# A change to a kernel

A Trainium2 kernel in raw Bass. Each change is traced through the code before it is run; then its result is given, and at the end why.

## The inputs

From the reference program:

~~~python
D_MODEL = 1024
BATCH = 1
SEQ = 256
DEPTH = 1
MLA_HEADS = 8
MLA_Q_RANK = 384
MLA_KV_RANK = 256
MLA_NOPE = 64
MLA_ROPE = 32
MLA_V = 64
ROPE_BASE = 10000.0
DIFF_HEADS = 4
DIFF_D = 64
IN_SPLITS = (MLA_Q_RANK, MLA_KV_RANK, MLA_ROPE,
             2 * DIFF_HEADS * DIFF_D, 2 * DIFF_HEADS * DIFF_D, DIFF_HEADS * 2 * DIFF_D)
IN_WIDTH = sum(IN_SPLITS)
IN_OFFSETS = tuple(int(v) for v in np.cumsum(IN_SPLITS)[:-1])
REL_BUCKETS = 32
REL_MAX_DIST = 128
MEM_LEN = 256
MEM_HEADS = 4
MEM_HEAD_DIM = D_MODEL // MEM_HEADS
D_FF = 2816
Q_BLOCK = 128
ALPHA = (2.0 * DEPTH) ** 0.25
BETA = (8.0 * DEPTH) ** -0.25
LN_EPS = 1e-5
RMS_EPS = 1e-6
DEPTH_2 = 2
HEAD_DIM = 64
N_HEADS = D_MODEL // HEAD_DIM
HEADS_A = (N_HEADS * 3) // 8
HEADS_B = N_HEADS // 4
HEADS_C = N_HEADS - HEADS_A - HEADS_B
D_A = HEADS_A * HEAD_DIM
D_B = HEADS_B * HEAD_DIM
D_C = HEADS_C * HEAD_DIM
D_MIX = D_A + D_B + D_C
D_PROJ = 2 * D_A + 2 * D_B + 3 * D_C
CONV_A_WIDTH = 31
CONV_C_WIDTH = 3
def setup_inputs(seed=0):
    out = dict(first_inputs(seed))
    for name, value in second_inputs(seed + 1).items():
        if name != "x":
            out[name + "_2"] = value
    for name, value in third_inputs(seed + 2).items():
        if name != "x":
            out[name + "_3"] = value
    return out
def setup_inputs(seed=0):
    import zlib
    import numpy as np
    out = dict(_drawn_inputs(seed))
    spreads = {}
    factors = {'q_norm_g': 8.0,
     'kv_norm_g': 8.0,
     'lam_q1': 3.017,
     'lam_k1': 4.56,
     'lam_q2': 2.973,
     'lam_k2': 4.108,
     'diff_norm_g': 3.338,
     'b_gate': 4.084,
     'norm1_g_3': 8.0,
     'q_norm_g_3': 8.0,
     'k_norm_g_3': 8.0,
     'conv_b_3': 8.0,
     'd_skip_3': 200.0,
     'ssd_norm_g_3': 8.0,
     'norm2_g_3': 8.0,
     'w_peer_q_3': 3.755,
     'peer_keys1_3': 3.769,
     'peer_keys2_3': 3.819,
     'peer_u_3': 4.098,
     'peer_v_3': 3.735}
    for name, (base, spread) in spreads.items():
        noise = np.random.default_rng([zlib.crc32(name.encode()), seed]).standard_normal(out[name].shape)
        drawn = base * np.exp(spread * noise) if base else spread * noise
        out[name] = __import__('jax').numpy.asarray(drawn.astype(out[name].dtype))
    for name, factor in factors.items():
        out[name] = (out[name] * factor).astype(out[name].dtype)
    return out
~~~

## The kernel

This version passes the check below. Parts that the changes do not touch are left out, as marked.

~~~python
import math
from contextlib import ExitStack
import numpy as np
import concourse.bass as bass
from concourse import mybir
from concourse.alu_op_type import AluOpType as ALU
F32 = mybir.dt.float32
F32R = mybir.dt.float32r
U32 = mybir.dt.uint32
ACT = mybir.ActivationFunctionType
AX = mybir.AxisListType
P = 128
D = 1024
SEQ = 256
NT = SEQ // P
KD = D // P
F = 2816
NF = F // P
RING = 4
PAIRS = 3
SLOT = 1024
LOOP = 12
HALF = 512
ALPHA = 2.0 ** 0.25
LN_EPS = 1e-5
RMS_EPS = 1e-6
# ... lines 27 to 37 left out
NKEY = 128
class Stage:
    def __init__(self, kind, slot, tile, cols, ends, split, widths=(), nk=0):
        self.kind, self.slot, self.tile, self.cols, self.split = kind, slot, tile, cols, split
        self.widths, self.nk, self.nslot, self.ntile = widths, nk, len(cols), len(ends)
        self.ends = [slot + e for e in ends]
# ... lines 44 to 48 left out
    slot = tile = 0
    def add(name, kind, cols, ends, split, **more):
        nonlocal slot, tile
        stages[name] = Stage(kind, slot, tile, cols, ends, split, **more)
        slot, tile = slot + len(cols), tile + len(ends)
    def tok(name, nk, widths, split=True):
# ... lines 55 to 63 left out
    def feat(name, ntile, split=True):
# ... lines 65 to 100 left out
    for st in stages.values():
# ... lines 102 to 106 left out
    end = slot
# ... lines 108 to 112 left out
STAGES, NSLOT, COLS, ORDER, RUN_END = plan()
# ... lines 114 to 135 left out
def down_slot(f, n, per):
    return per * n - 1 if f == n - 1 else per * (f + 1) + (1 if per == 3 else 0)
# ... lines 138 to 141 left out
        slot, c0 = s.slot, 0
# ... lines 143 to 277 left out
def build(nc, wstream, rows, mixrow, cols, diag, consts, relb, keys, x_tok, xT_in, memT_in, ws, out, tbuf):
    ctx = ExitStack()
    with ctx:
        def sb(name, shape, dt=F32):
            return ctx.enter_context(nc.sbuf_tensor(name, shape, dt))
        sems = {}
        def S(name):
            if name not in sems:
                sems[name] = ctx.enter_context(nc.semaphore(name))
            return sems[name]
        ring = sb("ring", [P, RING, SLOT])
        res = sb("res", [P, NT, D])
        wpair = sb("wpair", [P, 2, PAIRS, SLOT], F32R)
        xpair = sb("xpair", [P, 2, KD, SEQ], F32R)
        hpair = sb("hpair", [P, 2, 2, SEQ], F32R)
        arena = sb("arena", [P, 32768])
# ... lines 294 to 300 stand in the diff
            n = 1
# ... lines 302 to 310 left out
        bst = st[:, 0:24].rearrange("p (t a) -> p t a", t=2)
        mv = st[:, 24:28].rearrange("p (t a) -> p t a", t=2)
        sd, rstd, ms = st[:, 28:30], st[:, 30:32], st[:, 32:34]
        lam = st[:, 34:40]
        nmax = st[:, 40:48].rearrange("p (b e) -> p b e", e=2)
        ssum = st[:, 48:56].rearrange("p (b e) -> p b e", e=2)
# ... lines 317 to 322 stand in the diff
                    eng.wait_ge(S(f"lin_out{t}"), g)
# ... lines 324 to 328 left out
        def weights(pe, s, turn=0):
            split, o = ORDER[s]
            if split:
                pe.wait_ge(S("w_lo"), o + 1 + LOOP * turn)
                return wpair[:, 0, o % PAIRS], wpair[:, 1, o % PAIRS]
            pe.wait_ge(S(f"loaded{s % RING}"), 16 * (s // RING + 1))
            return (ring[:, s % RING],)
        class Splitter:
            def __init__(self, eng, high=False):
                self.eng, self.high, self.at = eng, high, 0
                self.slots = [s for s in range(NSLOT) if ORDER[s][0]]
# ... lines 340 to 356 left out
            def cover(self, name, n=-1, more=2):
                st = STAGES[name]
                if st.split:
                    end = min(st.ends[n] + more, RUN_END[st.slot])
                    self.to(ORDER[end - 1][1] + 1)
            def begin(self, name, n=3):
                self.to(ORDER[STAGES[name].slot][1] + n)
            def step(self, n=1):
                self.to(self.at + n)
        def products(pe, out_, a, b, start, stop_, signal=None):
            terms = [(0, 0), (0, 1), (1, 0)] if len(a) == 2 else [(0, 0)]
            for n, (i, j) in enumerate(terms):
                last = n == len(terms) - 1
                mm = pe.matmul(out_, a[i], b[j], start=start and n == 0, stop=stop_ and last)
                if last and signal is not None:
                    mm.then_inc(S(signal), 1)
                else:
                    release(mm)
        def part(w, c):
            return [a[:, c] for a in w]
        def bank(g, t):
            return psum[:, 2 * (g % 2) + t, :]
        held = []
        def hold(slot):
            held.append(slot)
# ... lines 382 to 385 left out
            def __init__(self, eng, name):
                self.eng, self.sem, self.n = eng, S(name), 0
            def mark(self, ins):
                ins.then_inc(self.sem, 1)
                self.n += 1
            def wait(self, but=0):
                if self.n > but:
                    self.eng.wait_ge(self.sem, self.n - but)
# ... lines 394 to 397 left out
            def __init__(self):
                self.at, self.of = 0, {}
# ... lines 400 to 412 left out
        Q = groups.of
# ... lines 414 to 416 left out
        def pe_tok(pe, name, src):
            s = STAGES[name]
            slot = s.slot
            for n, w in enumerate(s.widths):
                g = s.tile + n
# ... lines 422 to 438 stand in the diff
                g = s.tile + n
                if g >= 2:
                    wait_lin(pe, g - 1)
                for t in range(2):
                    for j in range(2):
                        slot = s.slot + 4 * n + 2 * t + j
# ... lines 445 to 453 left out
        def pe_transpose(pe, name, srcs, ready=None):
            for i, group in enumerate(srcs):
                if ready is not None and i % ready[2] == 0:
                    pe.wait_ge(S(ready[0]), ready[1] + i // ready[2] + 1)
                q = Q[name] + i
                if q >= 2:
                    pe.wait_ge(S(f"tr_out{q % 2}"), q // 2)
                for j, src in enumerate(group):
                    r = src.shape[-1]
                    mm = pe.transpose(psum[0:r, 6 + q % 2, j * P:(j + 1) * P], src, ident)
                    if j == 0 and len(group) > 1:
                        release(mm)
                mm.then_inc(S("tr_done"), 1)
        def out_transpose(eng, copy, parity, name, n, dst):
            for i in range(n):
                q = Q[name] + i
                if q % 2 == parity:
                    eng.wait_ge(S("tr_done"), q + 1)
                    to, frm = dst(i, psum[:, 6 + q % 2, :])
                    copy(to, frm).then_inc(S(f"tr_out{parity}"), 1)
        def pairs(src, n=KD):
            return [[src[:, t, c * P:(c + 1) * P] for c in range(c0, min(c0 + 2, n)) for t in range(NT)]
                    for c0 in range(0, n, 2)]
        def into(dst, n=KD):
            def f(i, b):
                m = min(2, n - 2 * i)
                return dst[:, 2 * i:2 * i + m, :], b[:, 0:m * SEQ].rearrange("p (c s) -> p c s", c=m)
# ... lines 481 to 511 stand in the diff
            n, per = (NKEY, 2) if peer else (NF, 3)
            f0 = FT0[name]
            def up(f, i=0):
                if f + f0 >= 2:
                    pe.wait_ge(S("hid_out"), f0 + f - 1 + (LOOP // per) * i)
                b = psum[:, 4 + (f0 + f) % 2, :]
                for j in range(per - 1):
                    slot = s.slot + up_slot(f, n, per) + j
                    w = weights(pe, slot, i)
                    for k in range(KD):
                        x_part(pe, k)
                        products(pe, b[:, j * SEQ:(j + 1) * SEQ], part(w, slice(k * P, (k + 1) * P)),
                                 [xpair[:, a, k, :] for a in (0, 1)], k == 0, k == KD - 1,
                                 "hid_done" if j == per - 2 and k == KD - 1 else None)
                    hold(slot)
            def down(f, i=0):
                slot = s.slot + down_slot(f, n, per)
                w = weights(pe, slot, i)
                if f == 0:
                    wait_lin(pe, s.tile)
                pe.wait_ge(S("hid_out"), f0 + f + 1 + (LOOP // per) * i)
# ... lines 533 to 541 stand in the diff
            for f in range(head):
                up(f + 1)
                down(f)
            with pe.Fori(0, turns) as i:
# ... lines 546 to 555 stand in the diff
            return small[:, 512 + (f % 2) * SEQ:512 + (f % 2 + 1) * SEQ]
        def loop_tiles(eng, split, name, per, step):
            n = NKEY if per == 2 else NF
            o = ORDER[STAGES[name].slot][1]
            body, head = LOOP // per, 2
            turns = (n - head - 1) // body
# ... lines 562 to 569 left out
            with eng.Fori(0, turns) as i:
                for f in range(head, head + body):
                    turn(f, i)
# ... lines 573 to 579 stand in the diff
                i = (LOOP // per) * i
                act.wait_ge(S("hid_done"), f0 + f + 1 + i)
                if f0 + f >= 2:
                    act.wait_ge(S("hid_out"), f0 + f - 1 + i)
                act.activation(gated(f0 + f), psum[:, 4 + (f0 + f) % 2, 0:SEQ],
                               ACT.Gelu if peer else ACT.Silu).then_inc(S("hid_act"), 1)
# ... lines 586 to 592 stand in the diff
                if f >= 2:
                    dve.wait_ge(S("down_done"), d0 + f - 1 + i)
# ... lines 595 to 601 left out
                dve.tensor_copy(hpair[:, 0, h % 2, :], whole(h)).then_inc(S("hid_hi"), 1)
                dve.wait_ge(S("hid_hi"), h + 1 + i)
# ... lines 604 to 672 stand in the diff
                    w = pcol[:, w0 + f * taps + k:w0 + f * taps + k + 1]
                    src = pad[:, f, k:k + SEQ]
# ... lines 675 to 683 left out
        class Attn:
            def __init__(self, name, heads, units, causal, qs, ks, vs, dv, bias, own_scale=None):
                self.u0, self.name, self.units, self.causal = U0[name], name, units, causal
                self.qs, self.ks, self.vs, self.dv, self.bias, self.scale = qs, ks, vs, dv, bias, own_scale
                self.heads = heads
            def nk(self, i):
# ... lines 690 to 803 left out
        oneh = region(21504, 512)[0:33, :]
        relx = region(22016, 8)[0:33, :]
        tsb = region(22528, 512)[0:8, :]
# ... lines 807 to 882 left out
        def tt(t):
            return slice(t * P, (t + 1) * P)
# ... lines 885 to 987 left out
        def _(pe):
# ... lines 989 to 991 left out
            def of(b, c0=0):
                return lambda k, t: [b[:, c0 + k, tt(t)]]
            x_comes("ffn0")
# ... lines 995 to 1004 stand in the diff
            pe_tok(pe, "gate", xt)
            pe.wait_ge(S("c_normed"), 1)
            pe_transpose(pe, "cq", [[cq[:, t, c * P:(c + 1) * P] for c in (0, 1) for t in range(NT)],
# ... lines 1008 to 1013 left out
            for name, src in (("q", qm), ("k", km)):
                pe_transpose(pe, name, [[src[:, t, h, :] for h in (2 * i, 2 * i + 1) for t in range(NT)]
# ... lines 1016 to 1021 stand in the diff
            pe_transpose(pe, "o", pairs(om))
            wait_tr(pe, Q["o"] + 4)
# ... lines 1024 to 1035 left out
            wait_lin(pe, STAGES["memo"].tile)
# ... lines 1037 to 1044 left out
            for l in range(2):
# ... lines 1046 to 1083 left out
                def wout(js):
                    ws_ = {j: weights(pe, st_out.slot + j)[0] for j in js}
                    for t in range(NT):
                        for n in range(2):
                            for j in js:
                                mm = pe.matmul(bank(st_out.tile + n, t), catT[:, WOUT_K[j], tt(t)],
                                               ws_[j][:, n * HALF:(n + 1) * HALF], start=(j == 0), stop=(j == KD - 1))
                                if j == KD - 1:
                                    mm.then_inc(S(f"lin_done{t}"), 1)
                                else:
# ... lines 1094 to 1100 stand in the diff
                    for f in range(3):
# ... lines 1102 to 1107 stand in the diff
                wait_tr(pe, Q[f"cata_{l}"] + 2)
                wout([5])
                wout([6, 7])
# ... lines 1111 to 1213 left out
            def spread(n, nr, first=False):
                pe.wait_ge(S("oh_ready"), nr + 1)
                pe.wait_ge(S("oh_act"), nr + 1)
                if not first:
                    pe.wait_ge(S("w_out"), nr - 3)
                for j in range(4):
                    mm = pe.matmul(psum[:, n % 4, j * P:(j + 1) * P], oh1[:, n % 2, j, :],
                                   oh2[:, n % 2, j, :].bitcast(F32), start=True, stop=True)
                mm.then_inc(S("w_done"), 1)
            wait_lin(pe, STAGES["peer"].tile)
# ... lines 1224 to 1231 left out
        def _(act):
# ... lines 1233 to 1245 left out
            for i in range(4):
                split.to(i)
                act.wait_ge(S(f"x_in{i}"), 16)
                if i == 3:
# ... lines 1250 to 1256 stand in the diff
            lin("qkd", 0, lambda n, b: copy(qkdT[:, 4 * n:4 * n + 2, :].rearrange("p c s -> p (c s)"), b))
# ... lines 1258 to 1284 left out
            act.activation(gst[:, 8:16], gst[:, 0:8], ACT.Sqrt).then_inc(S("od_sd"), 1)
            act_x(act, "o")
            split.cover("upm")
# ... lines 1288 to 1294 stand in the diff
            act_x(act, "ln2")
# ... lines 1296 to 1311 stand in the diff
                act.wait_ge(S("lin_done0"), s.tile + 1)
                copy(pf[:, 0:2, :].rearrange("p c s -> p (c s)"), bank(s.tile, 0)).then_inc(S("lin_out0"), 1)
                split.cover(f"cina{l}", more=0)
                act.wait_ge(S("lin_done0"), s.tile + 2)
                copy(pf[:, 4:6, :].rearrange("p c s -> p (c s)"), bank(s.tile + 1, 0)).then_inc(S("lin_out0"), 1)
# ... lines 1317 to 1329 left out
                act.activation(gst[:, 12:14], gst[:, 12:14], ACT.Sqrt).then_inc(S("a_sd"), 1)
                act.wait_ge(S("a_normed"), l + 1)
# ... lines 1332 to 1343 stand in the diff
                s = STAGES[name]
                for n in range(2):
                    split.cover(name, n)
                    for t in range(NT):
                        act.wait_ge(S(f"lin_done{t}"), s.tile + n + 1)
# ... lines 1349 to 1394 left out
            for n in range(4):
                split.cover("z", n)
                for t in range(NT):
                    act.wait_ge(S(f"lin_done{t}"), s.tile + n + 1)
                    act.activation(zz[:, t, n * HALF:(n + 1) * HALF], bank(s.tile + n, t), ACT.Silu)\
                        .then_inc(S(f"lin_out{t}"), 1)
            gates("gssd")
            act.wait_ge(S("y_ms"), 1)
            act.activation(grs, gst, ACT.Sqrt).then_inc(S("y_sd"), 1)
# ... lines 1404 to 1411 stand in the diff
                if n < 4:
                    split.cover("pq", n)
# ... lines 1414 to 1457 left out
        def _(dve):
# ... lines 1459 to 1461 left out
            def lin(name, t, put):
                s = STAGES[name]
                for n in range(s.ntile):
                    split.cover(name, n)
                    dve.wait_ge(S(f"lin_done{t}"), s.tile + n + 1)
                    put(n, bank(s.tile + n, t)).then_inc(S(f"lin_out{t}"), 1)
            def tr(name, n, dst):
                out_transpose(dve, copy, 1, name, n, dst)
# ... lines 1470 to 1487 stand in the diff
            dve.wait_ge(S("c_mixp"), 16)
# ... lines 1489 to 1596 left out
            for name in ("upm", "upd"):
                s = STAGES[name]
                for n in range(2):
                    split.cover(name, n)
                    for t in range(NT):
# ... lines 1602 to 1606 left out
                        else:
                            g = gate[:, t, D + n * HALF:D + (n + 1) * HALF]
                            dve.tensor_tensor(g, bank(s.tile + n, t), g, ALU.mult).then_inc(S(f"lin_out{t}"), 1)
                            dve.wait_ge(S(f"lin_out{t}"), s.tile + n + 1)
# ... lines 1611 to 1618 stand in the diff
            dve_x(dve, "ln2")
            lin("memq", 1, lambda n, b: copy(mqT[:, 4 * n + 2:4 * n + 4, :].rearrange("p c s -> p (c s)"), b))
            dve_attn(dve, chain, MEM, lambda j, o: scaled(
# ... lines 1622 to 1642 stand in the diff
                s = STAGES[f"cina{l}"]
                split.cover(f"cina{l}", 0)
                dve.wait_ge(S("lin_done1"), s.tile + 1)
                copy(pf[:, 2:4, :].rearrange("p c s -> p (c s)"), bank(s.tile, 1)).then_inc(S("lin_out1"), 1)
# ... lines 1647 to 1735 left out
                dve.nop().then_inc(S("row_used"), 1)
                dve.nop().then_inc(S("a_normed"), 1)
                if l == 0:
# ... lines 1739 to 1753 stand in the diff
            lin("qkv", 1, lambda n, b: copy(qkv[:, 1, n * HALF:(n + 1) * HALF], b))
# ... lines 1755 to 1946 left out
            for n in range(2):
                for t in range(NT):
                    c = slice(n * HALF, (n + 1) * HALF)
                    dve.wait_ge(S(f"lin_done{t}"), s.tile + n + 1)
                    dve.tensor_tensor(g3[:, t, c], bank(s.tile + n, t), g3[:, t, c], ALU.mult)\
                       .then_inc(S(f"lin_out{t}"), 1)
                    dve.wait_ge(S(f"lin_out{t}"), s.tile + n + 1)
                    chain(dve.tensor_tensor(mix3[:, t, c], mix3[:, t, c], g3[:, t, c], ALU.add))
# ... lines 1955 to 1963 stand in the diff
                chain.wait()
# ... lines 1965 to 1979 left out
            end = ORDER[s.slot + s.nslot - 1][1] + 1
# ... lines 1981 to 2070 left out
            with dve.Fori(1, SEQ // 16) as i:
                for n in range(4):
# ... lines 2073 to 2079 stand in the diff
    from concourse.bass_utils import run_bass_kernel_spmd
    x = {k: np.asarray(v) for k, v in inputs.items()}
# ... lines 2082 to 2099 left out
    tbuf = nc.dram_tensor("tbuf", (P, 8, 512), F32, kind="Internal").ap()
# ... lines 2101 to 2104 left out
~~~

## The check

Each version is built for the chip and then run in the instruction-level simulator with its race detector on. The run must end, and the outputs must be finite and agree with the reference within bounds. A version can fail by a data race, a semaphore race, a deadlock, NaN or inf, wrong values, a read of memory that it has not written, or a refusal by the build. The simulator fills memory that was never written with NaN and refuses most reads of bytes that still belong to an earlier tile.

## Change 1, to the kernel above

~~~diff
--- before.py
+++ after.py
@@ -294,7 +294,7 @@
         small = sb("small", [P, 2048])
         kc = sb("kc", [P, 384])
         pcol = sb("pcol", [P, NPC])
-        st = sb("st", [P, 100])
+        st = sb("st", [P, 112])
         psum = ctx.enter_context(nc.psum_tensor("psum", [P, 8, HALF], F32))
         ident, ut, iota = kc[:, K_ID:K_ID + P], kc[:, K_UT:K_UT + P], kc[:, K_IOTA:K_IOTA + P]
         def region(off, *dims):
@@ -317,6 +317,8 @@
         rsum = st[:, 56:64].rearrange("p (b e) -> p b e", e=2)
         gst = st[:, 64:80]
         grs = st[:, 80:96]
+        ssq = st[:, 96:100].rearrange("p (t h) -> p t h", t=2)
+        part_ms, eps_col, spare = st[:, 100:102], st[:, 102:103], st[:, 103:104]
         def wait_lin(eng, g):
             if g > 0:
                 for t in range(NT):
@@ -422,17 +424,19 @@
                 kper = s.per_slot(w)
                 if g >= 2:
                     wait_lin(pe, g - 1)
-                for k in range(s.nk):
-                    if k % kper == 0:
-                        ws_ = weights(pe, slot)
-                    x_part(pe, k)
-                    rhs = part(ws_, slice((k % kper) * w, (k % kper + 1) * w))
-                    end = k == s.nk - 1
+                for k0 in range(0, s.nk, kper):
+                    ks = range(k0, min(k0 + kper, s.nk))
+                    ws_ = weights(pe, slot)
+                    for k in ks:
+                        x_part(pe, k)
                     for t in range(NT):
-                        products(pe, bank(g, t)[:, 0:w], src(k, t), rhs, k == 0, end, f"lin_done{t}" if end else None)
-                    if end or k % kper == kper - 1:
-                        hold(slot)
-                        slot += 1
+                        for k in ks:
+                            rhs = part(ws_, slice((k - k0) * w, (k - k0 + 1) * w))
+                            end = k == s.nk - 1
+                            products(pe, bank(g, t)[:, 0:w], src(k, t), rhs, k == 0, end,
+                                     f"lin_done{t}" if end else None)
+                    hold(slot)
+                    slot += 1
         def pe_feat(pe, name, src, after=None):
             s = STAGES[name]
             for n in range(s.ntile):
@@ -481,31 +485,42 @@
             return f
         X_ORDER = ["ffn0", "ln1", "o", "mix", "ln2", "memo", "ln3", "n1_0", "mix_0", "n2_0", "n1_1", "mix_1", "n2_1", "norm1",
                    "mix3", "norm2"]
+        def quarter(i):
+            return slice(4 * (i % 2), 4 * (i % 2) + 4), tt(i // 2)
+        def x_block(name, i, a):
+            if name in NORMS:
+                f, t = quarter(i)
+                return xpair[:, a, f, t], psum[:, 6 + (Q[name] + i) % 2, :].rearrange("p (c s) -> p c s", c=4)
+            return xpair[:, a, 2 * i:2 * i + 2, :], psum[:, 6 + (Q[name] + i) % 2, :].rearrange("p (c s) -> p c s", c=2)
         def act_x(act, name):
             for i in range(4):
-                q = Q[name] + i
-                act.wait_ge(S("tr_done"), q + 1)
-                act.copy(xpair[:, 0, 2 * i:2 * i + 2, :], psum[:, 6 + q % 2, :].rearrange("p (c s) -> p c s", c=2))\
-                   .then_inc(S("x_hi"), 1)
+                act.wait_ge(S("tr_done"), Q[name] + i + 1)
+                to, frm = x_block(name, i, 0)
+                act.copy(to, frm).then_inc(S("x_hi"), 1)
+        def x_lo(dve, name, i):
+            dve.wait_ge(S("x_hi"), 4 * X_ORDER.index(name) + i + 1)
+            to, frm = x_block(name, i, 1)
+            dve.tensor_tensor(to, frm, x_block(name, i, 0)[0].bitcast(F32), ALU.subtract)\
+               .then_inc(S(f"tr_out{(Q[name] + i) % 2}"), 1)
         def dve_x(dve, name):
             for i in range(4):
-                q = Q[name] + i
-                dve.wait_ge(S("x_hi"), 4 * X_ORDER.index(name) + i + 1)
-                dve.tensor_tensor(xpair[:, 1, 2 * i:2 * i + 2, :], psum[:, 6 + q % 2, :]
-                                  .rearrange("p (c s) -> p c s", c=2), xpair[:, 0, 2 * i:2 * i + 2, :].bitcast(F32),
-                                  ALU.subtract).then_inc(S(f"tr_out{q % 2}"), 1)
+                x_lo(dve, name, i)
         fresh = []
         def x_comes(name):
             fresh.append((name, 0))
         def x_part(pe, k):
-            if fresh and k == 2 * fresh[0][1]:
-                name, i = fresh.pop()
+            if not fresh:
+                return
+            name, i = fresh[0]
+            step = 4 if name in NORMS else 2
+            if k == step * i:
                 if name == "ffn0":
                     pe.wait_ge(S("x0_lo"), i + 1)
                 else:
-                    q = Q[name] + i
+                    q = Q[name] + i + (2 if step == 4 else 0)
                     pe.wait_ge(S(f"tr_out{q % 2}"), q // 2 + 1)
-                if i < 3:
+                fresh.pop()
+                if step * (i + 1) < KD:
                     fresh.append((name, i + 1))
         def pe_ffn(pe, name, peer=False):
             s = STAGES[name]
@@ -533,9 +548,22 @@
                 for nn in range(2):
                     for t in range(NT):
                         products(pe, bank(s.tile + nn, t), [hpair[:, a, (f0 + f) % 2, tt(t)] for a in (0, 1)],
-                                 part(w, slice(nn * HALF, (nn + 1) * HALF)), f == 0, f == n - 1,
-                                 f"lin_done{t}" if f == n - 1 else "down_done" if nn + t == 2 else None)
+                                 part(w, slice(nn * HALF, (nn + 1) * HALF)), f == 0, False,
+                                 "down_done" if nn + t == 2 else None)
                 hold(slot)
+            def last_downs():
+                ws_ = []
+                for f in (n - 2, n - 1):
+                    ws_.append(weights(pe, s.slot + down_slot(f, n, per)))
+                    pe.wait_ge(S("hid_out"), f0 + f + 1)
+                for t in range(NT):
+                    for nn in range(2):
+                        for f, w in zip((n - 2, n - 1), ws_):
+                            products(pe, bank(s.tile + nn, t), [hpair[:, a, (f0 + f) % 2, tt(t)] for a in (0, 1)],
+                                     part(w, slice(nn * HALF, (nn + 1) * HALF)), False, f == n - 1,
+                                     f"lin_done{t}" if f == n - 1 else None)
+                for f in (n - 2, n - 1):
+                    hold(s.slot + down_slot(f, n, per))
             body, head = LOOP // per, 2
             turns = (n - head - 1) // body
             up(0)
@@ -546,10 +574,11 @@
                 for f in range(head, head + body):
                     up(f + 1, i)
                     down(f, i)
-            for f in range(head + turns * body, n):
-                if f + 1 < n:
-                    up(f + 1)
-                down(f)
+            for f in range(head + turns * body, n - 1):
+                up(f + 1)
+                if f < n - 2:
+                    down(f)
+            last_downs()
         def whole(f):
             return small[:, (f % 2) * SEQ:(f % 2 + 1) * SEQ]
         def gated(f):
@@ -573,7 +602,7 @@
             for f in range(head + turns * body, n):
                 turn(f)
             split.at = o + per * n
-            split.cover(name)
+            split.cover(name, more=1)
         def act_ffn(act, split, name, peer=False):
             f0, per = FT0[name], 2 if peer else 3
             def step(f, i):
@@ -586,7 +615,7 @@
             loop_tiles(act, split, name, per, step)
         def dve_ffn(dve, split, name, weight=None):
             f0, per = FT0[name], 3 if weight is None else 2
-            d0 = f0 - f0 // NF
+            d0 = f0 - 2 * (f0 // NF)
             def step(f, i):
                 i = (LOOP // per) * i
                 dve.wait_ge(S("hid_act"), f0 + f + 1 + i)
@@ -604,69 +633,127 @@
                 dve.tensor_tensor(hpair[:, 1, h % 2, :], whole(h), hpair[:, 0, h % 2, :].bitcast(F32), ALU.subtract)\
                    .then_inc(S("hid_out"), 1)
             loop_tiles(dve, split, name, per, step)
-        def dve_residual(dve, split, name, scale):
-            split.cover(name)
-            s = STAGES[name]
-            for nn in range(2):
-                g = s.tile + nn
-                for t in range(NT):
-                    dve.wait_ge(S(f"lin_done{t}"), g + 1)
-                    r = res[:, t, nn * HALF:(nn + 1) * HALF]
-                    dve.scalar_tensor_tensor(out=r, in0=bank(g, t), scalar=scale, in1=r, op0=ALU.mult,
-                                             op1=ALU.add).then_inc(S(f"lin_out{t}"), 1)
-            wait_lin(dve, s.tile + 2)
         NORMS = ["ln1", "ln2", "ln3", "ln4", "n1_0", "mix_0", "n2_0", "n1_1", "mix_1", "n2_1", "final", "norm1",
                  "norm2"]
+        RMS = [n for n in NORMS if not n.startswith("ln")]
         hn = region(26624, NT, D)
         def row_of(name):
             return par[:, ROW[name] % 2, :]
         def wait_row(eng, name):
             m = ROW[name]
             eng.wait_ge(S(f"row{m % 2}"), 16 * (m // 2 + 1))
-        def dve_norm(dve, chain, name, layer, eps, dst=None):
+        LAYER = ["ln1", "ln2", "ln3", "ln4"]
+        SOURCE = {"n2_0": "wout0", "n2_1": "wout1", "mix_0": "ffn2", "mix_1": "ffn4", "n1_1": "ffn3", "final": "ffn5",
+                  "norm2": "wo3"}
+        BEFORE = {"n1_0": "ln4", "norm1": "final"}
+        def halves(h):
+            return slice(h * HALF, (h + 1) * HALF)
+        class Rows:
+            def __init__(self, dve, chain, stage, scale):
+                self.dve, self.chain, self.s, self.scale = dve, chain, STAGES[stage], scale
+            def add(self, t, h):
+                r = res[:, t, halves(h)]
+                self.dve.wait_ge(S(f"lin_done{t}"), self.s.tile + h + 1)
+                self.dve.scalar_tensor_tensor(out=r, in0=bank(self.s.tile + h, t), scalar=self.scale, in1=r, op0=ALU.mult,
+                                              op1=ALU.add).then_inc(S(f"lin_out{t}"), 1)
+            def added(self, t, h=1):
+                self.dve.wait_ge(S(f"lin_out{t}"), self.s.tile + h + 1)
+            def stats(self, t, h):
+                self.added(t, h)
+                self.chain.mark(self.dve.bn_stats(bst[:, t, 6 * h:6 * h + 6], res[:, t, halves(h)]))
+            def spread(self, t, eps):
+                self.chain.wait()
+                self.chain(self.dve.bn_aggr(mv[:, t, :], bst[:, t, :]))
+                self.dve.tensor_scalar(ms[:, t:t + 1], mv[:, t, 1:2], eps, None, ALU.add).then_inc(S("norm_ms"), 1)
+            def rstd(self, name, t):
+                self.dve.wait_ge(S("norm_sd"), 2 * NORMS.index(name) + t + 1)
+                self.chain(self.dve.reciprocal(rstd[:, t:t + 1], sd[:, t:t + 1]))
+            def rms(self, name, t, h, dst):
+                self.dve.scalar_tensor_tensor(out=dst[:, t, halves(h)], in0=res[:, t, halves(h)],
+                                              scalar=rstd[:, t:t + 1], in1=row_of(name)[:, halves(h)], op0=ALU.mult,
+                                              op1=ALU.mult).then_inc(S("normed"), 1)
+            def layer(self, name, t, h):
+                r, row = res[:, t, halves(h)], row_of(name)
+                self.chain(self.dve.scalar_tensor_tensor(out=r, in0=r, scalar=mv[:, t, 0:1], in1=row[:, halves(h)],
+                                                         op0=ALU.subtract, op1=ALU.mult))
+                self.dve.scalar_tensor_tensor(out=r, in0=r, scalar=rstd[:, t:t + 1], in1=row[:, D:][:, halves(h)],
+                                              op0=ALU.mult, op1=ALU.add).then_inc(S("normed"), 1)
+            def normed(self, name, t, h=1):
+                self.dve.wait_ge(S("normed"), 4 * NORMS.index(name) + 2 * t + h + 1)
+            def row_used(self, name):
+                self.normed(name, 1)
+                self.dve.nop().then_inc(S("row_used"), 1)
+        def dve_rms(dve, rows, name, joint):
+            rows.add(0, 0)
+            rows.add(*((0, 1) if joint else (1, 0)))
+            rows.add(*((1, 0) if joint else (0, 1)))
+            wait_row(dve, name)
+            if not joint:
+                rows.add(1, 1)
+            rows.added(0)
+            rows.rstd(name, 0)
+            rows.rms(name, 0, 0, hn)
+            if joint:
+                rows.add(1, 1)
+            rows.rms(name, 0, 1, hn)
+            rows.added(1)
+            rows.rstd(name, 1)
+            rows.rms(name, 1, 0, hn)
+            x_lo(dve, name, 0)
+            rows.rms(name, 1, 1, hn)
+            x_lo(dve, name, 1)
+            x_lo(dve, name, 2)
+            x_lo(dve, name, 3)
+            rows.row_used(name)
+        def dve_layer(dve, rows, name, eps, joint):
+            wait_row(dve, name)
+            rows.add(0, 0)
+            if not joint:
+                rows.add(1, 0)
+            rows.stats(0, 0)
+            rows.add(0, 1)
+            if not joint:
+                rows.stats(1, 0)
+                rows.add(1, 1)
+            rows.stats(0, 1)
+            rows.spread(0, eps)
+            if joint:
+                rows.add(1, 0)
+                rows.stats(1, 0)
+                rows.add(1, 1)
+            rows.stats(1, 1)
+            rows.spread(1, eps)
+            for t in range(NT):
+                rows.rstd(name, t)
+                rows.layer(name, t, 0)
+                rows.layer(name, t, 1)
+        def act_sqrt(act, name):
             i = NORMS.index(name)
-            wait_row(dve, name)
-            for t in range(NT):
+            act.activation(spare, eps_col, ACT.Sqrt)
+            for t in range(NT):
+                one = slice(t, t + 1)
+                if name in LAYER:
+                    act.wait_ge(S("norm_ms"), 2 * LAYER.index(name) + t + 1)
+                    act.activation(sd[:, one], ms[:, one], ACT.Sqrt).then_inc(S("norm_sd"), 1)
+                    continue
                 for h in range(2):
-                    chain.mark(dve.bn_stats(bst[:, t, 6 * h:6 * h + 6], res[:, t, h * HALF:(h + 1) * HALF]))
-            chain.wait()
-            for t in range(NT):
-                chain.mark(dve.bn_aggr(mv[:, t, :], bst[:, t, :]))
-            chain.wait()
-            if layer:
-                chain(dve.tensor_scalar(ms, mv[:, :, 1], eps, None, ALU.add))
-            else:
-                chain(dve.tensor_tensor(ms, mv[:, :, 0], mv[:, :, 0], ALU.mult))
-                chain(dve.scalar_tensor_tensor(out=ms, in0=mv[:, :, 1], scalar=eps, in1=ms, op0=ALU.add, op1=ALU.add))
-            dve.nop().then_inc(S("norm_ms"), 1)
-            dve.wait_ge(S("norm_sd"), i + 1)
-            chain(dve.reciprocal(rstd, sd))
-            row = row_of(name)
-            for h in range(2):
-                c = slice(h * HALF, (h + 1) * HALF)
-                if layer:
-                    for t in range(NT):
-                        chain.mark(dve.scalar_tensor_tensor(out=res[:, t, c], in0=res[:, t, c], scalar=mv[:, t, 0:1],
-                                                            in1=row[:, c], op0=ALU.subtract, op1=ALU.mult))
-                    chain.wait()
-                    for t in range(NT):
-                        chain.mark(dve.scalar_tensor_tensor(out=res[:, t, c], in0=res[:, t, c],
-                                                            scalar=rstd[:, t:t + 1],
-                                                            in1=row[:, D + h * HALF:D + (h + 1) * HALF],
-                                                            op0=ALU.mult, op1=ALU.add))
-                else:
-                    for t in range(NT):
-                        chain.mark(dve.scalar_tensor_tensor(out=dst[:, t, c], in0=res[:, t, c],
-                                                            scalar=rstd[:, t:t + 1], in1=row[:, c], op0=ALU.mult,
-                                                            op1=ALU.mult))
-                chain.wait()
-                dve.nop().then_inc(S("normed"), 1)
-            dve.nop().then_inc(S("row_used"), 1)
-        def act_norm(act, name):
-            act.wait_ge(S("norm_ms"), NORMS.index(name) + 1)
-            act.activation(sd, ms, ACT.Sqrt).then_inc(S("norm_sd"), 1)
+                    if name in BEFORE:
+                        act.wait_ge(S("normed"), 4 * NORMS.index(BEFORE[name]) + 2 * t + h + 1)
+                    else:
+                        act.wait_ge(S(f"lin_out{t}"), STAGES[SOURCE[name]].tile + h + 1)
+                    act.activation(hn[:, t, halves(h)], res[:, t, halves(h)], ACT.Square,
+                                   accum_out=ssq[:, t, h:h + 1]).then_inc(S("norm_sq"), 1)
+                    act.wait_ge(S("norm_sq"), 4 * RMS.index(name) + 2 * t + h + 1)
+                    if h == 0:
+                        act.activation(part_ms[:, one], ssq[:, t, 0:1], ACT.Identity, bias=eps_col,
+                                       scale=1.0 / D).then_inc(S("norm_part"), 1)
+                    else:
+                        act.wait_ge(S("norm_part"), 2 * RMS.index(name) + t + 1)
+                        act.activation(sd[:, one], ssq[:, t, 1:2], ACT.Sqrt, bias=part_ms[:, one],
+                                       scale=1.0 / D).then_inc(S("norm_sd"), 1)
         def pe_norm(pe, name, src):
-            pe_transpose(pe, name, pairs(src), ("normed", 2 * NORMS.index(name), 2))
+            pe_transpose(pe, name, [[src[:, i // 2, c * P:(c + 1) * P] for c in range(4 * (i % 2), 4 * (i % 2) + 4)]
+                                    for i in range(4)], ("normed", 4 * NORMS.index(name), 1))
         def conv(eng, chain, pad, acc, tiles, upto, taps, w0, b0=None):
             for k in range(upto):
                 for f in tiles:
@@ -995,10 +1082,9 @@
             pe_ffn(pe, "ffn0")
             pe.wait_ge(S("c_oneh"), 16)
             pe.wait_ge(S("c_rel"), 16)
-            pe.matmul(psum[0:8, 6, :], relx, oneh, start=True, stop=True).then_inc(S("rel_done"), 1)
             pe.wait_ge(S("c_base"), 16)
-            pe.wait_ge(S("trow"), 1)
             pe_norm(pe, "ln1", res)
+            pe.matmul(psum[0:8, 4, :], relx, oneh, start=True, stop=True).then_inc(S("rel_done"), 1)
             x_comes("ln1")
             pe_tok(pe, "proj", xt)
             pe_feat(pe, "qkd", X)
@@ -1016,6 +1102,7 @@
                                         for i in range(4)])
             wait_tr(pe, Q["k"] + 4)
             wait_lin(pe, STAGES["upm"].tile)
+            pe.wait_ge(S("trow"), 1)
             pe_attn(pe, MLA)
             pe_attn(pe, DIFF)
             pe.wait_ge(S("om_ready"), 1)
@@ -1094,7 +1181,7 @@
                                     release(mm)
                     for j in js:
                         hold(st_out.slot + j)
-                for j in range(5):
+                for j in range(3):
                     wout([j])
                 pe.wait_ge(S("conv_a"), l + 1)
                 for t in range(NT):
@@ -1102,6 +1189,8 @@
                         mm = pe.matmul(psum[:, 4 + t, f * P:(f + 1) * P], cacc[:, f, tt(t)], ident, start=False,
                                        stop=(f == 2))
                         release(mm) if f < 2 else mm.then_inc(S("ca_done"), 1)
+                for j in (3, 4):
+                    wout([j])
                 pe.wait_ge(S("a_act"), l + 1)
                 pe_transpose(pe, f"cata_{l}", [[cat[:, t, c * P:(c + 1) * P] for c in (0, 1) for t in range(NT)],
                                                [cat[:, t, 2 * P:3 * P] for t in range(NT)]])
@@ -1250,7 +1339,7 @@
                     act.dma_start(res[:, :, :], x_tok.rearrange("b (t p) d -> p (b t) d", p=P)).then_inc(S("x_res"), 16)
                 copy(xpair[:, 0, 2 * i:2 * i + 2, :], x32[:, 2 * i:2 * i + 2, :]).then_inc(S("x_hi"), 1)
             act_ffn(act, split, "ffn0")
-            act_norm(act, "ln1")
+            act_sqrt(act, "ln1")
             act_x(act, "ln1")
             lin("proj", 0, lambda n, b: copy([cq[:, 0, :], ckv[:, 0, :], vd[:, 0].rearrange("p h d -> p (h d)")][n],
                                              b[:, 0:STAGES["proj"].widths[n]]))
@@ -1288,7 +1377,7 @@
             split.cover("upd")
             act_x(act, "mix")
             split.cover("wo")
-            act_norm(act, "ln2")
+            act_sqrt(act, "ln2")
             lin("memk", 0, lambda n, b: copy(mkT[:, 4 * n:4 * n + 2, :].rearrange("p c s -> p (c s)"), b))
             lin("memv", 0, lambda n, b: copy(mvv[:, 0, n * HALF:(n + 1) * HALF], b))
             split.begin("memq")
@@ -1296,16 +1385,16 @@
             lin("memq", 0, lambda n, b: copy(mqT[:, 4 * n:4 * n + 2, :].rearrange("p c s -> p (c s)"), b))
             act_attn(act, MEM)
             act_x(act, "memo")
-            split.cover("memo")
-            act_norm(act, "ln3")
+            split.cover("memo", more=1)
+            act_sqrt(act, "ln3")
             act_x(act, "ln3")
             act_ffn(act, split, "ffn1")
-            act_norm(act, "ln4")
+            act_sqrt(act, "ln4")
             for l in range(2):
-                act_norm(act, f"n1_{l}")
+                act_sqrt(act, f"n1_{l}")
                 act_x(act, f"n1_{l}")
                 act_ffn(act, split, f"ffn{2 + 2 * l}")
-                act_norm(act, f"mix_{l}")
+                act_sqrt(act, f"mix_{l}")
                 act_x(act, f"mix_{l}")
                 s = STAGES[f"cina{l}"]
                 split.cover(f"cina{l}", 0)
@@ -1332,12 +1421,12 @@
                 act.activation(cat[:, :, 0:384], atok[:, :, :], ACT.Silu).then_inc(S("a_act"), 1)
                 tr(f"cata_{l}", 2, lambda i, b: (catT[:, 2 * i:2 * i + 2 - i, :],
                                                  b[:, 0:512 - 256 * i].rearrange("p (c s) -> p c s", s=SEQ)))
-                split.begin(f"ffn{3 + 2 * l}", 2)
-                act_norm(act, f"n2_{l}")
+                split.begin(f"ffn{3 + 2 * l}", 1)
+                act_sqrt(act, f"n2_{l}")
                 act_x(act, f"n2_{l}")
                 act_ffn(act, split, f"ffn{3 + 2 * l}")
-            act_norm(act, "final")
-            act_norm(act, "norm1")
+            act_sqrt(act, "final")
+            act_sqrt(act, "norm1")
             act_x(act, "norm1")
             lin("qkv", 0, lambda n, b: copy(qkv[:, 0, n * HALF:(n + 1) * HALF], b))
             def gates(name):
@@ -1404,8 +1493,8 @@
             tr("y3", 8, into(y3T, 16))
             split.begin("wo3")
             act_x(act, "mix3")
-            split.cover("wo3")
-            act_norm(act, "norm2")
+            split.cover("wo3", more=1)
+            act_sqrt(act, "norm2")
             act_x(act, "norm2")
             s = STAGES["pq"]
             for n in range(5):
@@ -1470,18 +1559,20 @@
             def finish():
                 chain.wait()
                 dve.nop().then_inc(S("final_ready"), 1)
+            chain(dve.memset(eps_col, RMS_EPS))
             for i in range(4):
                 split.to(i)
                 dve.wait_ge(S("x_hi"), i + 1)
                 dve.tensor_tensor(xpair[:, 1, 2 * i:2 * i + 2, :], x32[:, 2 * i:2 * i + 2, :],
                                   xpair[:, 0, 2 * i:2 * i + 2, :].bitcast(F32), ALU.subtract).then_inc(S("x0_lo"), 1)
             dve_ffn(dve, split, "ffn0")
+            dve.wait_ge(S("x_res"), 16)
+            rows = Rows(dve, chain, "ffn0", 0.5 / ALPHA)
+            dve_layer(dve, rows, "ln1", LN_EPS / ALPHA ** 2, True)
+            rows.row_used("ln1")
+            dve_x(dve, "ln1")
             dve.wait_ge(S("rel_done"), 1)
-            copy(tsb, psum[0:8, 6, :]).then_inc(S("trow"), 1)
-            dve.wait_ge(S("x_res"), 16)
-            dve_residual(dve, split, "ffn0", 0.5 / ALPHA)
-            dve_norm(dve, chain, "ln1", True, LN_EPS / ALPHA ** 2)
-            dve_x(dve, "ln1")
+            copy(tsb, psum[0:8, 4, :]).then_inc(S("trow"), 1)
             lin("proj", 1, lambda n, b: copy([cq[:, 1, :], ckv[:, 1, :], vd[:, 1].rearrange("p h d -> p (h d)")][n],
                                              b[:, 0:STAGES["proj"].widths[n]]))
             lin("qkd", 1, lambda n, b: copy(qkdT[:, 4 * n + 2:4 * n + 4, :].rearrange("p c s -> p (c s)"), b))
@@ -1611,8 +1702,10 @@
                             chain(dve.tensor_tensor(mix[:, t, c], mix[:, t, c], g, ALU.add))
             dve.nop().then_inc(S("mixed"), 1)
             dve_x(dve, "mix")
-            dve_residual(dve, split, "wo", 1.0 / ALPHA)
-            dve_norm(dve, chain, "ln2", True, LN_EPS / ALPHA ** 2)
+            split.cover("wo")
+            rows = Rows(dve, chain, "wo", 1.0 / ALPHA)
+            dve_layer(dve, rows, "ln2", LN_EPS / ALPHA ** 2, False)
+            rows.row_used("ln2")
             lin("memk", 1, lambda n, b: copy(mkT[:, 4 * n + 2:4 * n + 4, :].rearrange("p c s -> p (c s)"), b))
             lin("memv", 1, lambda n, b: copy(mvv[:, 1, n * HALF:(n + 1) * HALF], b))
             split.begin("memq")
@@ -1622,21 +1715,50 @@
                 j, o, mo[:, j % 2, 512 * (j // 2):512 * (j // 2) + 512].rearrange("p (e d) -> p e d", e=2), 256))
             dve.nop().then_inc(S("mo_ready"), 1)
             dve_x(dve, "memo")
-            dve_residual(dve, split, "memo", 1.0 / ALPHA)
-            dve_norm(dve, chain, "ln3", True, LN_EPS / ALPHA ** 2)
+            split.cover("memo", more=1)
+            rows = Rows(dve, chain, "memo", 1.0 / ALPHA)
+            dve_layer(dve, rows, "ln3", LN_EPS / ALPHA ** 2, False)
+            rows.row_used("ln3")
             dve.nop().then_inc(S("ws_free"), 1)
             dve_x(dve, "ln3")
             dve_ffn(dve, split, "ffn1")
-            dve_residual(dve, split, "ffn1", 0.5 / ALPHA)
-            dve_norm(dve, chain, "ln4", True, LN_EPS / ALPHA ** 2)
+            rows = Rows(dve, chain, "ffn1", 0.5 / ALPHA)
+            eps = LN_EPS / ALPHA ** 2
+            wait_row(dve, "ln4")
+            rows.add(0, 0)
+            rows.stats(0, 0)
+            rows.add(0, 1)
+            rows.stats(0, 1)
+            rows.spread(0, eps)
+            rows.add(1, 0)
+            rows.stats(1, 0)
+            rows.rstd("ln4", 0)
+            rows.layer("ln4", 0, 0)
+            rows.add(1, 1)
+            rows.stats(1, 1)
+            rows.spread(1, eps)
+            rows.layer("ln4", 0, 1)
+            rows.rstd("ln4", 1)
+            rows.layer("ln4", 1, 0)
+            rows.layer("ln4", 1, 1)
+            rows.row_used("ln4")
+            wait_row(dve, "n1_0")
+            rows.rstd("n1_0", 0)
+            rows.rms("n1_0", 0, 0, hn)
+            rows.rms("n1_0", 0, 1, hn)
+            rows.rstd("n1_0", 1)
+            rows.rms("n1_0", 1, 0, hn)
+            x_lo(dve, "n1_0", 0)
+            rows.rms("n1_0", 1, 1, hn)
+            for i in range(1, 4):
+                x_lo(dve, "n1_0", i)
+            rows.row_used("n1_0")
             dve.wait_ge(S("c_col"), 16)
             for l in range(2):
-                dve_norm(dve, chain, f"n1_{l}", False, RMS_EPS, hn)
-                dve_x(dve, f"n1_{l}")
+                if l > 0:
+                    dve_rms(dve, Rows(dve, chain, "ffn3", 0.5), "n1_1", True)
                 dve_ffn(dve, split, f"ffn{2 + 2 * l}")
-                dve_residual(dve, split, f"ffn{2 + 2 * l}", 0.5)
-                dve_norm(dve, chain, f"mix_{l}", False, RMS_EPS, hn)
-                dve_x(dve, f"mix_{l}")
+                dve_rms(dve, Rows(dve, chain, f"ffn{2 + 2 * l}", 0.5), f"mix_{l}", True)
                 dve.wait_ge(S("c_ws"), 16 * (l + 1))
                 chain.mark(dve.tensor_tensor(wsm, wsT, ut.unsqueeze(1).to_broadcast([P, 4, P]), ALU.mult))
                 chain(dve.memset(apad[:, :, 0:CONV_A - 1], 0.0))
@@ -1739,15 +1861,35 @@
                     dve.nop().then_inc(S("ws_free"), 1)
                 tr(f"cata_{l}", 2, lambda i, b: (catT[:, 2 * i:2 * i + 2 - i, :],
                                                  b[:, 0:512 - 256 * i].rearrange("p (c s) -> p c s", s=SEQ)))
-                dve_residual(dve, split, f"wout{l}", 1.0)
-                split.begin(f"ffn{3 + 2 * l}", 2)
-                dve_norm(dve, chain, f"n2_{l}", False, RMS_EPS, hn)
-                dve_x(dve, f"n2_{l}")
+                split.begin(f"ffn{3 + 2 * l}", 1)
+                dve_rms(dve, Rows(dve, chain, f"wout{l}", 1.0), f"n2_{l}", True)
                 dve_ffn(dve, split, f"ffn{3 + 2 * l}")
-                dve_residual(dve, split, f"ffn{3 + 2 * l}", 0.5)
-            dve_norm(dve, chain, "final", False, RMS_EPS, res)
-            dve_norm(dve, chain, "norm1", False, RMS_EPS, hn)
-            dve_x(dve, "norm1")
+            rows = Rows(dve, chain, "ffn5", 0.5)
+            wait_row(dve, "final")
+            rows.add(0, 0)
+            rows.add(0, 1)
+            rows.add(1, 0)
+            rows.added(0)
+            rows.rstd("final", 0)
+            rows.rms("final", 0, 0, res)
+            rows.add(1, 1)
+            rows.rms("final", 0, 1, res)
+            rows.added(1)
+            rows.rstd("final", 1)
+            rows.rms("final", 1, 0, res)
+            rows.rms("final", 1, 1, res)
+            rows.row_used("final")
+            wait_row(dve, "norm1")
+            rows.rstd("norm1", 0)
+            rows.rms("norm1", 0, 0, hn)
+            rows.rms("norm1", 0, 1, hn)
+            rows.rstd("norm1", 1)
+            rows.rms("norm1", 1, 0, hn)
+            x_lo(dve, "norm1", 0)
+            rows.rms("norm1", 1, 1, hn)
+            for i in range(1, 4):
+                x_lo(dve, "norm1", i)
+            rows.row_used("norm1")
             wait_row(dve, "heads")
             chain(copy(hrow, row_of("heads")[:, 0:256]))
             dve.nop().then_inc(S("row_used"), 1)
@@ -1955,9 +2097,8 @@
             dve.nop().then_inc(S("mix3"), 1)
             split.begin("wo3")
             dve_x(dve, "mix3")
-            dve_residual(dve, split, "wo3", 1.0)
-            dve_norm(dve, chain, "norm2", False, RMS_EPS, hn)
-            dve_x(dve, "norm2")
+            split.cover("wo3", more=1)
+            dve_rms(dve, Rows(dve, chain, "wo3", 1.0), "norm2", False)
             def top16(units, between=lambda: None):
                 for v, ix, a, b in units:
                     chain.mark(dve.max(v[:, 0:8], a))
@@ -2073,7 +2214,12 @@
                     onehots(n, i * 4 + n)
             dve.wait_ge(S("w_out"), SEQ // 4)
             dve_ffn(dve, split, "peer", weight=lambda e: wexp[:, :, bass.ds(e, 1)].rearrange("p s o -> p (s o)"))
-            dve_residual(dve, split, "peer", 1.0)
+            rows = Rows(dve, chain, "peer", 1.0)
+            for t in range(NT):
+                for h in range(2):
+                    rows.add(t, h)
+            rows.added(0)
+            rows.added(1)
             finish()
 def kernel(**inputs):
     import concourse.bacc as bacc
~~~

### Trace

1. Hunks in diff order.
 - `st` grows to 112 columns. New: `ssq` 96:100, `part_ms` 100:102, `eps_col` 102, `spare` 103.
 - `pe_tok`: the token tile t now lies outside k within one slot.
 - `x_block`/`x_lo`/`x_part`: norm transposes move as four blocks of 4 chunks by one t, through banks 6/7.
 - `pe_ffn`: the last two downs are joined in `last_downs`. `cover(name, more=1)`. `d0` subtracts 2 per FFN.
 - `Rows`, `dve_rms`, `dve_layer` and `act_sqrt` replace residual and norm. They touch `norm_sq`, `norm_part`, `norm_sd`, `norm_ms`, `normed`, `hn` and `res`.
 - The rel matmul moves from bank 6 to bank 4, after the `ln1` transposes; the `trow` wait moves to before `pe_attn(pe, MLA)`.
 - `wout` 3 and 4 move behind the conv transposes. `begin(ffn3/5, 1)`, and `more=1` for memo and wo3.
 - The DVE program is rewritten for ln4/n1_0, final/norm1 and the peer tail.

2. New columns. `eps_col` is written by `chain(dve.memset(eps_col, RMS_EPS))` at the head of the DVE program. ACT first reads it in `act_sqrt(act, "ln1")`, after `act_ffn`, which waited on `hid_out` from later DVE work. So the read is ordered. `spare` ends at column 104 of 112. Whether a left-out line uses 96:100 cannot be seen.

3. `pe_tok`, width 512, `kper`=2, `nk`=8: k0=0,2,4,6. Per slot, t0 takes both k, then t1. `start` is k==0 and falls once per bank. `end` is k==7, once per t, giving one `lin_done0` and one `lin_done1` per tile as before. `hold(slot)` follows all reads of the slot. Closed.

4. `x_part` for a norm: block i holds chunks 4(i%2).. and token tile i//2. k=0 waits for q=Q+2, the same parity as Q+0, so blocks 0 and 2 are in. k=4 has i=1, q=Q+3, covering 1 and 3; then 4*2<8 is false and the list is empty. Step 2 gives i=0..3. `pe_norm` sends `src[:, i // 2, c]` with c from 4(i%2), matching `quarter`. Closed.

5. FFN with n=22, per=3. f=0,1; Fori body 4, turns (22-3)//4=4, f=2..17; tail f=18,19,20: up(19) down(18), up(20) down(19), up(21). Then `last_downs` takes 20 and 21. `down_done` counts 20 per FFN, and `d0 = f0 - 2 * (f0 // NF)` gives 20 per FFN. At f=21 DVE waits for d0+20, which is down(19): issued before `last_downs`. For peer, n=128, turns=20, tail 122..126, and downs stop at 125; f=127 waits for 126 of them. Closed.

6. Can two held weight slots starve the splitters? down(20) is slot 64 and down(21) slot 65 of the stage. With three pairs, 64 reuses 61 and 65 reuses 62; both are released inside up(21). Slot 66 reuses 63, released by the first product of `last_downs`. Slot 67 would reuse 64, which is released only after `last_downs`, by transposes that need the norm. `cover(name, more=1)` stops at 66, and the removed residual also removes its cover of two. No cycle. `begin(..., 1)` needs wout slot 4's ring buffer, released before the norm.

7. hpair reuse: the next FFN's f=0 skips `down_done`, but the DVE adds wait for both `lin_done` of both tiles first. The stop flag now comes only from f==n-1, once per bank.

8. Bank conflicts: `last_downs` runs t outer, nn inner. `add(0,0)` reads bank(g,0) while PE is on bank(g+1,0), a different bank. `wout([6, 7])` has the same order, fitting `joint=True`; wo, memo and wo3 finish tile by tile and use False.

9. Counters. `normed` rises 4 per norm in order 00, 01, 10, 11 in `dve_rms`, `dve_layer`, ln4, n1_0, final and norm1. `norm_sd` rises 2 per name, `norm_ms` 2 per layer norm, `norm_sq` 4 and `norm_part` 2 per RMS norm. ACT's call order equals NORMS. Closed.

10. Same-engine reads. The Trainium skill (VectorE) says the DRAIN does not make a same-engine read-after-write safe, and a ScalarE accumulator read by the next op as scale comes stale. Here ACT waits on `norm_sq` before reading `ssq` and on `norm_part` before using `part_ms` as bias. DVE waits via `added` before statistics, through `chain` for `mv` and `rstd`, and `row_used` waits for `normed`. Closed.

11. Final/norm1: DVE overwrites res[0] only after `norm_sd` for t=0, which ACT issues after waiting for both squares of t=0. norm1 squares wait for `normed` of final. sd[0] is rewritten only after DVE's reciprocal was chained. ln4/n1_0 has the same shape. Deadlock in ln4? `rstd("ln4",0)` precedes `spread(1)`, but ACT serves t=0 first. ACT enters `act_x` only after both t; every `add` in `dve_rms` precedes the first `x_lo`. Closed.

12. `hn` is now ACT's scratch for Square. DVE's rms of a tile follows `norm_sd`, hence both squares of that tile, and PE reads only after `normed`. Earlier transposes of hn were seen by ACT through `tr_done`. The new early write is in `n2_l`: ACT writes hn[:,0] while PE may still read `catT` for t=1. Whether `catT` overlaps 26624..28671 is in left-out lines. For wo3, PE reads xpair rather than hn.

13. Rel matmul: bank 4 was last used by up(20), whose readers precede the `hid_out` awaited in `last_downs`. proj and later projections use banks 0-3, transposes 6/7. The next use of bank 4 visible is attention, after `pe.wait_ge(S("trow"), 1)`. DVE's `rel_done` wait follows `dve_x`, and PE issues the matmul right after the ln1 transposes. Could `c_base` depend on `trow`? Its wait now precedes the matmul. It stands before the first use of `ident`, and no other printed wait there covers the constants, so it reads as their load. The DMA queue lines that wait on `trow`, and their order against the ln1 row load, are left out.

14. wout: with 3 and 4 later, `conv_a` waits on DVE work that needs no slot those two free in the printed lines. j==0 starts and j==7 ends as before. Bank 4+t receives the convolution transposes, apart from wout's banks.

15. Peer tail: four adds in matching order, `added(0)` and `added(1)`, then `finish()`. `lin_out` reaches tile+2 for both t.

16. Weighing: no printed line gives a fault. The riskiest new access is ACT's Square into `hn` with `accum_out`. It closes against DVE by the `norm_sq` wait and `norm_sd`, leaving only an unseen overlap. The second risk is the moved rel matmul, closed by the `trow` wait before attention. The forecast is a pass.

Verdict before the run: it passes the check (chance of passing: 72 in 100).

### Result

The version passed the check. It also gave the right result on a Trainium2 chip.

## Why change 1 passed

A near version failed with a data race:

~~~text
RaceCondition: Single-core race (core 0)
READ(res) without proper synchronization with prior op WRITE(res) which is DVE instruction #647, but this READ is only synchronized with DVE instructions through #645.
Prior Instruction I-15918 : DVE TensorScalarPtr out=[dt.float32@res_set+1536:[[2048, 128], [1, 512]]] in=[dt.float32@res_set+1536:[[2048, 128], [1, 512]], dt.float32@st_set+26:[[112, 128], [1, 1]], dt.float32@arena_set+29184:[[32768, 128], [1, 512]]] op0=AluOpType.subtract reverse0=False op1=AluOpType.mult reverse1=False apply_transpose=False is_tensor_scalar_addr=False is_scalar_tensor_tensor=True is_tensor_tensor_scan=False negate_second_output=False  update:S[dve_step]++1
[cut]
~~~

From that version to this one:

~~~diff
--- before.py
+++ after.py
@@ -1741,10 +1741,10 @@
             rows.rstd("ln4", 1)
             rows.layer("ln4", 1, 0)
+            rows.layer("ln4", 1, 1)
+            rows.row_used("ln4")
             wait_row(dve, "n1_0")
             rows.rstd("n1_0", 0)
             rows.rms("n1_0", 0, 0, hn)
             rows.rms("n1_0", 0, 1, hn)
-            rows.layer("ln4", 1, 1)
-            rows.row_used("ln4")
             rows.rstd("n1_0", 1)
             rows.rms("n1_0", 1, 0, hn)
~~~

The version holds because `normed` is a bare count shared by several producers, and the DVE order makes each count mean what its waiter assumes. For `n1_0`, ACT reads `res` behind `act.wait_ge(S("normed"), 4 * NORMS.index(BEFORE[name]) + 2 * t + h + 1)`. `BEFORE` gives "ln4", index 3, so the last half (t=1, h=1) needs 16. In this version the four `rows.layer("ln4", ...)` calls give 13, 14, 15 and 16, and `rows.layer("ln4", 1, 1)` stands before any `rows.rms("n1_0", ...)`.

In the near version two rms calls stood ahead of that layer call. After `layer("ln4", 1, 0)` gave 15, `rows.rms("n1_0", 0, 0, hn)` gave 16. ACT's wait could then end before the last half was normalised.

The message fits. Its write is the `subtract` into `res_set+1536`, the first instruction of `layer("ln4", 1, 1)`, DVE #647, and the read is ordered only through #645. By the printed order #645 is likely `rms("n1_0", 0, 0, hn)`, two instructions earlier. The message does not name the reader; it is likely ACT's `Square` on `res[:, 1, halves(1)]`. The rule comes from the code's count, and the message confirms the missing order.

The trace in hindsight. The forecast was right. Step 9 decided it: it lists `normed` rising in order 00, 01, 10, 11 for ln4 and then n1_0, which is the property the near version lacked. Step 11 names the matching wait for final and norm1 and says ln4/n1_0 has the same shape. Step 16 ranked `hn` as riskiest. Steps 2, 6, 12, 13 and 14 rest partly on left-out lines: other uses of 96:100, slot layout, where `catT` lies, what waits on `trow`, and what `conv_a` needs. The simulator pass settles these for its checks, and the chip run gave the right result.

To carry over. When instructions of two norms that increment one counting semaphore are interleaved, recount which instruction supplies each awaited value, especially the last half of the earlier norm. A wait of the form base plus index holds only while the instruction it needs gives its increment at that count or an earlier one.
